# A change to a kernel

A Trainium2 kernel in raw Bass. Each change is traced through the code before it is run; then its result is given, and at the end why.

## The inputs

From the reference program:

~~~python
D_MODEL = 1024
BATCH = 1
SEQ = 512
DEPTH = 1
GDN_HEADS = 8
GDN_DK = 128
GDN_DV = 128
GDN_CONV = 4
GDN_CHUNK = 64
FOX_HEADS = 8
FOX_DH = 128
FOX_BLOCK = 128
D_FF = 4 * D_MODEL
EPS = 1e-6
GDN_QK_W = GDN_HEADS * GDN_DK
GDN_V_W = GDN_HEADS * GDN_DV
FOX_W = FOX_HEADS * FOX_DH
IN_SPLITS = (GDN_QK_W, GDN_QK_W, GDN_V_W, GDN_V_W, GDN_HEADS, GDN_HEADS,
             FOX_W, FOX_W, FOX_W, FOX_HEADS, D_MODEL, D_MODEL)
N_IN = sum(IN_SPLITS)
RET_HEADS = 4
RET_QK_DIM = 128
RET_V_DIM = 256
RET_CHUNK = 128
ATTN_Q_HEADS = 16
ATTN_KV_HEADS = 2
ATTN_HEAD_DIM = 64
WINDOW = 128
ATTN_BLOCK = 128
D_FF_2 = -(-8 * D_MODEL // (3 * 256)) * 256
ROPE_THETA = 10000.0
RET_QK = RET_HEADS * RET_QK_DIM
RET_V = RET_HEADS * RET_V_DIM
ATTN_Q = ATTN_Q_HEADS * ATTN_HEAD_DIM
ATTN_KV = ATTN_KV_HEADS * ATTN_HEAD_DIM
SPLITS = [RET_QK, RET_QK, RET_V, RET_V, ATTN_Q, ATTN_KV, ATTN_KV, D_MODEL, D_MODEL]
D_IN = sum(SPLITS)
_drawn_inputs = setup_inputs
def setup_inputs(seed=0):
    out = dict(first_inputs(seed))
    for name, value in second_inputs(seed + 1).items():
        if name != "x":
            out[name + "_2"] = value
    return out
def setup_inputs(seed=0):
    import zlib
    import numpy as np
    out = dict(_drawn_inputs(seed))
    spreads = {}
    factors = {'norm_mix_g': 3.9,
     'gdn_norm_g': 7.448,
     'fox_q_norm_g': 8.0,
     'fox_k_norm_g': 8.0,
     'norm_mlp_g': 2.804,
     'ln1_g_2': 5.96,
     'b_in_2': 3.689,
     'ret_norm_g_2': 24.643,
     'attn_sinks_2': 200.0,
     'ln2_g_2': 17.281,
     'lnf_g_2': 21.591}
    for name, (base, spread) in spreads.items():
        noise = np.random.default_rng([zlib.crc32(name.encode()), seed]).standard_normal(out[name].shape)
        drawn = base * np.exp(spread * noise) if base else spread * noise
        out[name] = __import__('jax').numpy.asarray(drawn.astype(out[name].dtype))
    for name, factor in factors.items():
        out[name] = (out[name] * factor).astype(out[name].dtype)
    return out
~~~

## The kernel

This version passes the check below. Parts that the changes do not touch are left out, as marked.

~~~python
from contextlib import ExitStack
import numpy as np
import concourse.bass as bass
from concourse import mybir
from concourse.alu_op_type import AluOpType as ALU
ACT = mybir.ActivationFunctionType
AX = mybir.AxisListType
F32 = mybir.dt.float32
F32R = mybir.dt.float32r
P = 128
T = 512
NT = T // P
D = 1024
KT = D // P
EPS = 1e-6
HEADS = 8
LEVELS = 7
SCALE = float(P) ** -0.5
SLOTS = 4
STOP, DBGT = 0, 'a'
DVE_STEPS, LATE_STEPS = 28, 11
LEAD = 2
# ... lines 23 to 25 left out
def slab_order():
    order = []
    q, k, v, z = 0, D, 2 * D, 3 * D
    fq = 4 * D + 16
# ... lines 30 to 58 left out
class Phase:
    def __init__(self, n, iters, before=None):
# ... lines 61 to 71 left out
    def index(self, i, j):
        return self.first + i * self.n + j
# ... lines 74 to 88 left out
def program(nc, dram, out):
    order = slab_order()
    ph_heads = Phase(7, HEADS)
# ... lines 92 to 102 left out
    with ExitStack() as ctx:
# ... lines 104 to 126 left out
        u_lo = at("u_lo", [P, KT, T], 64 * KiB, F32R)
# ... lines 128 to 139 left out
        h_res = at("residual", [P, KT, T], 176 * KiB)
        small = Bump(196 * KiB, LIMIT)
        ident = small("ident", [P, P])
        ones = small("ones", [P, P])
        mhalf = small("minus_half", [P, 16])
# ... lines 145 to 149 left out
        r_col = small("r_col", [P, NT])
        head_gain = small("head_gain", [P, 3])
        ps = [ctx.enter_context(nc.psum_tensor(f"bank{n}", [P, T], F32)) for n in range(8)]
        bank_slab = ps[0:2]
        bA, bB, bC, bD, bE, bF = ps[2:8]
        sems = {}
        def sem(name):
            if name not in sems:
                sems[name] = ctx.enter_context(nc.semaphore(name))
            return sems[name]
        s_raw = [sem(f"slab_landed{s}") for s in range(SLOTS)]
        s_hi, s_lo, s_used = sem("slab_hi"), sem("slab_lo"), sem("slab_used")
        s_taken = sem("slab_taken")
# ... lines 163 to 173 left out
        def load_slab(sp, ph, i, j):
            wait_slab(sp, s_lo, ph, i, j)
            s = ph.slot(j)
            src = dram["slabs"][bass.ds(ph.index(i, j), 1), :, :].rearrange("a p n -> (a p) n")
            sp.dma_start(raw[s][:].rearrange("p k c -> p (k c)"), src).then_inc(s_raw[s], 16)
        def split_hi(act, ph, i, j):
            s = ph.slot(j)
            wait_slab(act, s_used, ph, i, j)
            act.wait_ge(s_raw[s], ph.landed(i, j))
            act.copy(w_hi[s][:], raw[s][:]).then_inc(s_hi, 1)
# ... lines 184 to 188 left out
        def slab_products(pe, ph, i, j, bank, x_hi, x_lo, ks=range(KT), n_k=KT):
# ... lines 190 to 192 left out
            for k in ks:
# ... lines 194 to 196 left out
                mm = pe.matmul(bank, w_lo[s][:, k, :], x_hi[:, k, :], start=False, stop=last)
            if ks[-1] == n_k - 1:
                mm.then_inc(s_used, 1)
        Q_G, Q_LF, Q_LFPREV, Q_GCUM, Q_BETA, Q_BEG, Q_EGL = range(7)
        NQ = 7
        head = Bump(112 * KiB, 196 * KiB)
        table = head("table", [P, HEADS, NQ, NT])
        conv_w = head("conv_w", [P, HEADS, 12])
        upper = head("upper", [P, P])
        level_mask = head("level_mask", [P, LEVELS, P])
        neg_mask = head("neg_mask", [P, P])
        h_small = head("h_small", [P, NQ, NT])
        h_conv = head("h_conv", [P, 12])
        rawq = [head(f"raw_qkv{n}", [P, 3 + T]) for n in range(3)]
        raw_z, raw_fq, raw_fk, raw_fv = [head(f"raw_{n}", [P, T]) for n in ("z", "fq", "fk", "fv")]
        cq, ck, cv, sz = [head(n, [P, T]) for n in ("cq", "ck", "cv", "silu_z")]
        ssc, rsc = head("ssc", [P, 16]), head("rsc", [P, 16])
        cols = head("cols", [P, 6, NT])
# ... lines 215 to 229 left out
        fqt, fkt, fvt = [head(f"fox_{n}", [P, T]) for n in ("q", "k", "v")]
        cumr = head("cum_row", [P, T])
        sb_, pr, pt = head("logits", [P, T]), head("probs", [P, T]), head("probs_t", [P, T])
# ... lines 233 to 256 stand in the diff
        def run(tokens, stages, slab, evac):
            for tok in tokens:
                if is_slab(tok):
                    if slab:
                        slab(*slab_part(tok))
                elif is_evac(tok):
                    if evac:
                        evac(int(tok[1:]))
                elif tok in stages:
# ... lines 266 to 272 stand in the diff
        class Steps:
            def __init__(self, eng, s):
                self.eng, self.sem, self.n, self.base = eng, s, 0, None
            def value(self):
                return self.n if self.base is None else self.base + self.n
            def __call__(self, ins):
                self.n += 1
                ins.then_inc(self.sem, 1)
                self.eng.wait_ge(self.sem, self.value())
            def rounds(self, start, per, c):
                self.base, self.n = start + c * per, 0
# ... lines 284 to 298 stand in the diff
            if n > 0:
                act.wait_ge(sem("h_new"), (n - 1) * KT + m + 1)
            act.activation(u_hi[:, m, :], h_res[:, m, :], ACT.Copy, scale=gains[:, n, m:m + 1])\
                .then_inc(sem("u_hi"), 1)
        def part_lo(dve, n, m):
            dve.wait_ge(sem("u_hi"), n * KT + m + 1)
            dve.scalar_tensor_tensor(out=u_lo[:, m, :], in0=h_res[:, m, :], scalar=gains[:, n, m:m + 1],
                                     in1=u_hi[:, m, :].bitcast(F32), op0=ALU.mult, op1=ALU.subtract)\
                .then_inc(sem("u_lo"), 1)
        def residual_add(dve, bank, m, count=True):
            ins = dve.tensor_tensor(h_res[:, m, :], h_res[:, m, :], bank[:], ALU.add)
            ins.then_inc(sem("h_new") if count else sem("h_part"), 1)
        def norm_pool_scale(pool, n):
            pool.wait_ge(sem("norm_ms"), n + 1)
            pool.tensor_tensor(r_col[:], ms_col[:], mhalf[:, 0:NT], ALU.pow).then_inc(sem("norm_pool"), 1)
            pool.wait_ge(sem("norm_pool"), 2 * n + 1)
# ... lines 315 to 322 stand in the diff
            pe.wait_ge(sem("norm_pool"), 2 * n + 2)
            pe.matmul(bF[:], ones[:], r_diag[:].rearrange("p n c -> p (n c)"), start=True, stop=True)\
                .then_inc(sem("norm_ps"), 1)
        def norm_dve(dve, n):
            dve.wait_ge(sem("norm_ps"), 2 * n + 1)
            dve.tensor_scalar(ms_col[:], bF[:, 0:NT], 1.0 / D, EPS, ALU.mult, ALU.add).then_inc(sem("norm_ms"), 1)
        def norm_dve_row(dve, n):
            dve.wait_ge(sem("norm_ps"), 2 * n + 2)
            dve.tensor_copy(r_row[:], bF[:]).then_inc(sem("norm_row"), 1)
# ... lines 332 to 369 left out
        def merge_dve(dve, ph, rnd, bias=None):
# ... lines 371 to 404 left out
                    pe.wait_ge(sem("h_new"), (n - 1) * KT + m - 1)
# ... lines 406 to 423 left out
                    dve.wait_ge(sem("ld_x"), 32)
# ... lines 425 to 447 left out
                        pe.wait_ge(sem("h_new"), KT + j - 9) if is_last(i) else \
# ... lines 449 to 451 left out
                            pe.wait_ge(sem("u_lo"), 2 * KT)
                            pe.wait_ge(sem("h_new"), KT)
# ... lines 454 to 552 left out
        R_DEST = [r_q, r_k, r_v[0], r_v[1], a_q[0], a_q[1], r_g[0], r_g[1]]
# ... lines 554 to 567 left out
        O_BANK = [bC, bC, bE, bE]
# ... lines 569 to 576 left out
                            pe.wait_ge(sem("u_lo"), 3 * KT)
                            pe.wait_ge(sem("h_new"), 2 * KT)
# ... lines 579 to 745 left out
        def ret_dve(dve, step):
# ... lines 747 to 754 left out
            def per_round(tokens, ph, i, c):
# ... lines 756 to 838 left out
                def yo():
                    dve.wait_ge(sem("gn_ps"), 3 * c + 3)
                    for e in range(2):
                        ins = dve.scalar_tensor_tensor(out=y_r[e][:], in0=y_r[e][:], scalar=hg[:, e:e + 1], in1=bA[:],
# ... lines 843 to 848 left out
                    for e in range(2):
                        dst = br_a[:, bass.ds(2 * c + e, 1), :].rearrange("p a t -> p (a t)")
                        dve.tensor_tensor(dst, y_r[e][:], gn_th[e], ALU.mult).then_inc(sem("ret_out"), 1)
                def logits(u):
# ... lines 853 to 858 left out
                    for lo, hi, bank in ((P, 2 * P, x_), (2 * P, 4 * P, x_), (4 * P, 6 * P, y_), (6 * P, 8 * P, y_)):
                        ins = dve.scalar_tensor_tensor(out=flat[:, lo:hi], in0=bank[:, lo % 512:lo % 512 + hi - lo],
# ... lines 861 to 872 left out
                def ev(a_):
                    dve.wait_ge(sem("att_ps"), 2 * c + a_ + 1)
                    dst = br_b[:, bass.ds(2 * c + a_, 1), :].rearrange("p a t -> p (a t)")
# ... lines 876 to 895 left out
        def ret_pool(pool):
            def per_round(tokens, ph, i, c):
                def slab(j, t):
                    if t == 0:
                        split_lo(pool, ph, i, j + LEAD)
                def rs():
                    pool.wait_ge(sem("gn_ms"), c + 1)
                    pool.tensor_tensor(grs[:], gsc[:], mhalf[:, 0:NT], ALU.pow).then_inc(sem("gn_scale"), 1)
                    pool.wait_ge(sem("gn_scale"), 2 * c + 1)
                    pool.tensor_tensor(r_diag[:], over_tiles(ident[:]), over_cols(grs[:]), ALU.mult)\
                        .then_inc(sem("gn_scale"), 1)
                def probs(u):
                    pool.wait_ge(sem("att_inv"), 4 * c + u + 1)
                    pool.tensor_tensor(pr2[u % 2][:], pr2[u % 2][:],
                                       rd2[:].unsqueeze(2).to_broadcast([P, NT, 2 * P]), ALU.mult)\
                        .then_inc(sem("probs2"), 1)
                stages = {"rs": rs}
                for u in range(4):
                    stages[f"L{u}"] = lambda u=u: probs(u)
                run(tokens, stages, slab, None)
# ... lines 916 to 918 left out
            return (sem("h_new"), 3 * KT + m + 1) if p == 2 else (sem("ffn_part"), 8 * p + m + 1)
# ... lines 920 to 924 left out
                            pe.wait_ge(sem("u_lo"), 4 * KT)
                            pe.wait_ge(sem("h_new"), 3 * KT)
# ... lines 927 to 1077 left out
        def _(sp):
            h_view = dram["x_t"].rearrange("(k p) t -> p k t", p=P)
            for name, dst, src in (
# ... lines 1081 to 1092 stand in the diff
            for ph in phases[:{1: 1, 2: 2, 3: 4, 4: 6}.get(STOP, 99)]:
                if ph is ph_mlp:
                    sp.wait_ge(sem("branch_taken"), 2 * KT + 1)
                    for name, dst in TAB2:
                        sp.dma_start(dst[:], dram[name]).then_inc(sem("ld_tab2"), 16)
                if ph is ph_out1:
                    sp.wait_ge(sem("branches_done"), 1)
                    sp.dma_start(h_res[:], h_view).then_inc(sem("ld_x"), 16)
                start = 1 if ph is ph_heads else 0
                if ph.iters - start > 1:
                    with sp.Fori(start, ph.iters) as i:
# ... lines 1104 to 1109 left out
            for j in range(LEAD):
                load_slab(sp, last, last.iters, j)
            if STOP:
                DBG = {1: DBGT and {"a": br_a, "b": br_b}[DBGT][:], 4: DBGT and {"a": br_a, "b": br_b}[DBGT][:], 2: m_hi[:].bitcast(F32), 3: h_res[:]}[STOP]
                sp.wait_ge(sem("dbg"), 1)
                sp.dma_start(out.rearrange("(k p) t -> p k t", p=P), DBG).then_inc(sem("stored"), 16)
                sp.wait_ge(sem("stored"), 16)
                return
            for m in range(KT):
                sp.wait_ge(sem("result"), m + 1)
                sp.dma_start(out[m * P:(m + 1) * P, :], h_res[:, m, :]).then_inc(sem("stored"), 16)
# ... lines 1121 to 1141 stand in the diff
                    mm = pe.matmul(out_[:, c], lhs[:, c], rhs[:, c], start=start, stop=stop)
                return mm
            def transposes(out_, in_, n=NT):
                for k in range(n):
                    c = slice(k * P, (k + 1) * P)
                    mm = pe.transpose(out_[:, c], in_[:, c], ident[:])
                return mm
            def head_round(tokens, i, c):
                def slab(j, t):
                    bank = bank_slab[HEAD_BANK[j]]
# ... lines 1152 to 1159 stand in the diff
                        pe.wait_ge(sem("nmax"), 4 * c + 4)
                    for x in range(4):
                        pe.wait_ge(sem("sq"), 4 * i + x + 1)
                        for n in range(NT):
# ... lines 1164 to 1169 stand in the diff
                    transposes(bD, raw_fv).then_inc(sem("fvt_ps"), 1)
                def rows():
                    pe.wait_ge(sem("diag"), 5 * c + 1)
                    pe.matmul(bB[:], ones[:], d_g[:], start=True, stop=True).then_inc(sem("row_ps"), 1)
                    pe.wait_ge(sem("diag"), 5 * c + 2)
                    pe.matmul(bC[:], ones[:], d_b[:], start=True, stop=True).then_inc(sem("row_ps"), 1)
                    pe.wait_ge(sem("diag"), 5 * c + 3)
                    pe.matmul(bA[:], ones[:], d_q[:], start=True, stop=True).then_inc(sem("row_ps"), 1)
                def frows():
                    pe.wait_ge(sem("diag"), 5 * c + 4)
                    pe.matmul(bE[:], ones[:], d_rk[:], start=True, stop=True).then_inc(sem("fox_rows_ps"), 1)
                    pe.wait_ge(sem("diag"), 5 * c + 5)
                    pe.wait_ge(sem("fvt"), c + 1)
                    pe.matmul(bD[:], ones[:], d_cum[:], start=True, stop=True).then_inc(sem("fox_rows_ps"), 1)
                def tkv():
                    pe.wait_ge(sem("dif"), c + 1)
# ... lines 1186 to 1194 stand in the diff
                    pe.wait_ge(sem("kv_scaled"), 2 * c + 2)
                    pe.wait_ge(sem("z0"), c + 1)
                    transposes(bC, zi).then_inc(sem("x0_ps"), 1)
                def level_y(l):
# ... lines 1199 to 1204 left out
                    tiles(bA, atm[l % 2], xi).then_inc(sem("y_ps"), 1)
# ... lines 1206 to 1214 left out
                def vk():
# ... lines 1216 to 1218 left out
                def rec(n):
# ... lines 1220 to 1230 left out
                    mm = pe.matmul(bC[:, c_], vn[:], att[:, c_], start=False, stop=True)
# ... lines 1232 to 1235 left out
                def osq():
                    pe.wait_ge(sem("o_read"), 2 * c + 1)
                    for n in range(NT):
                        mm = pe.matmul(bA[:, n:n + 1], osq_[:, n * P:(n + 1) * P], ones[:, 0:1], start=True, stop=True)
                    mm.then_inc(sem("o_norm_ps"), 1)
                def orow():
# ... lines 1242 to 1256 left out
                def outs(i_):
                    pe.wait_ge(sem("pt"), 4 * c + i_ + 1)
                    if i_ == 0:
                        pe.wait_ge(s_taken, 7 * c + 7)
                    for j in range(i_ + 1):
                        mm = pe.matmul(bF[:, i_ * P:(i_ + 1) * P], fvt[:, j * P:(j + 1) * P], pt[:, j * P:(j + 1) * P],
# ... lines 1263 to 1269 stand in the diff
                    stages[f"X{l}"] = lambda l=l: level_x(l)
                for n in range(NT):
                    stages[f"r{n}"] = lambda n=n: rec(n)
# ... lines 1273 to 1275 left out
                run(tokens, stages, slab, None)
            head_rounds(pe, head_round)
# ... lines 1278 to 1303 stand in the diff
                    else:
                        act.wait_ge(s_taken, 7 * c + 7)
                    if x == 2:
                        act.wait_ge(sem("silu"), 4 * i + 1)
                    act.activation(th[x][:], (cq, ck, cv, raw_z)[x][:], ACT.Tanh, scale=0.5)\
                        .then_inc(sem("tanh"), 1)
                def squares(pair):
                    for x in (2 * pair, 2 * pair + 1):
                        if pair == 0:
                            act.wait_ge(sem("silu"), 4 * i + x + 1)
                        else:
                            act.wait_ge(s_taken, 7 * i + 5)
                        act.activation(sq[x][:], (cq, ck, raw_fq, raw_fk)[x][:], ACT.Square).then_inc(sem("sq"), 1)
                def fq_():
                    act.activation(fqt[:], raw_fq[:], ACT.Copy, scale=head_gain[:, 1:2]).then_inc(sem("fq"), 1)
                def fvt_():
                    act.wait_ge(sem("fvt_ps"), c + 1)
                    act.copy(fvt[:], bD[:]).then_inc(sem("fvt"), 1)
                def rows():
                    act.wait_ge(sem("row_ps"), 3 * c + 1)
                    act.activation(e_g[:], bB[:], ACT.Exp).then_inc(sem("eg"), 1)
                def dif():
                    act.wait_ge(sem("dif"), c + 1)
                    act.activation(dt_[:], dt_[:], ACT.Exp).then_inc(sem("edif"), 1)
                def frows():
                    act.wait_ge(sem("fox_rows_ps"), 2 * c + 2)
                    act.copy(cumr[:], bD[:]).then_inc(sem("cumr"), 1)
                def xt():
# ... lines 1332 to 1336 left out
                def vk():
                    act.wait_ge(sem("val_kc_ps"), 2 * c + 1)
                    act.copy(vp[:], bA[:]).then_inc(sem("val"), 1)
                def osq():
                    act.wait_ge(sem("o_ps"), c + 1)
                    act.activation(osq_[:], bC[:], ACT.Square).then_inc(sem("o_read"), 1)
                    act.activation(on[:], bC[:], ACT.Copy, scale=head_gain[:, 0:1]).then_inc(sem("o_read"), 1)
                def probs(i_):
# ... lines 1345 to 1348 left out
                    act.activation(pr[:, 0:w], sb_[:, 0:w], ACT.Exp, bias=nmax[:, i_:i_ + 1],
                                   accum_out=lsum[:, i_:i_ + 1]).then_inc(sem("exp"), 1)
                def probs_t(i_):
# ... lines 1352 to 1358 stand in the diff
                for l in range(1, LEVELS):
                    stages[f"Y{l}"] = lambda l=l: level_y(l)
# ... lines 1361 to 1367 left out
        def _(dve):
            step = Steps(dve, sem("dve_step"))
            dve.memset(ones[:], 1.0)
            for n, name in enumerate(("gate_taken", "branch_taken", "merged")):
                dve.memset(rawq[n][:, 0:3], 0.0).then_inc(sem(name), 1)
            dve.wait_ge(sem("ld_small"), 80)
# ... lines 1374 to 1419 stand in the diff
                    dve.wait_ge(s_used, ph_heads.index(i, j) + 1)
                    if c is not None and j == 3:
                        dve.wait_ge(sem("fq"), c + 1)
# ... lines 1423 to 1443 stand in the diff
                    dve.scalar_tensor_tensor(out=dst[:], in0=th[x][:], scalar=1.0, in1=src[:], op0=ALU.add,
                                             op1=ALU.mult).then_inc(sem("silu"), 1)
                def cols_():
                    dve.wait_ge(sem("ssq_ps"), i + 1)
                    dve.tensor_scalar(ssc[:, 0:8], bD[:, 0:8], 4 * EPS, None, ALU.add)
                    dve.tensor_scalar(ssc[:, 8:16], bD[:, 8:16], 1.0 / P, EPS, ALU.mult, ALU.add)\
                        .then_inc(sem("ssc"), 1)
                    step(dve.tensor_scalar(h_small[:].rearrange("p q n -> p (q n)"),
                                           table[:, bass.ds(i, 1), :, :].rearrange("p a q n -> p (a q n)"),
# ... lines 1453 to 1461 left out
                        .then_inc(sem("cols"), 1)
                    dve.wait_ge(sem("cols"), i + 1)
                def dif():
                    dve.wait_ge(sem("eg"), c + 1)
                    step(dve.tensor_tensor(c4(dt_[:]), c4(bB[:]), over_cols(h_small[:, Q_GCUM, :]), ALU.subtract))
                    dve.tensor_scalar(dt_[:], dt_[:], 0.0, None, ALU.min).then_inc(sem("dif"), 1)
                    dve.tensor_scalar(dec[:], e_g[:, P - 1:T:P], 1.0, None, ALU.mult)
                def dt():
# ... lines 1470 to 1476 left out
                    dve.tensor_tensor(e_g[:], bA[:], e_g[:], ALU.mult).then_inc(sem("decays"), 1)
                    dve.wait_ge(sem("decays"), 2 * c + 2)
                    step(dve.tensor_tensor(qdec[:], e_g[:], cq[:], ALU.mult))
                def frows():
# ... lines 1481 to 1483 left out
                def tkv():
                    dve.wait_ge(sem("tk_tv_ps"), 2 * c + 1)
                    dve.tensor_tensor(c4(kp[:]), c4(bB[:]), over_cols(cols[:, C_KB, :]), ALU.mult)
                    dve.tensor_tensor(c4(kd[:]), c4(bB[:]), over_cols(cols[:, C_KD, :]), ALU.mult)\
                        .then_inc(sem("kv_scaled"), 1)
# ... lines 1489 to 1497 stand in the diff
                    dve.wait_ge(sem("atm"), 7 * c + 1)
                    dve.tensor_tensor(c4(zi[:]), over_tiles(ident[:]), c4(atm[0][:]), ALU.subtract)\
                        .then_inc(sem("z0"), 1)
                def level_x(l):
                    if l < LEVELS - 1:
                        dve.wait_ge(sem("xy_ps"), 5 * c + l)
                        dve.tensor_tensor(xi[:], xi[:], bB[:], ALU.subtract).then_inc(sem("x_new"), 1)
                    dve.wait_ge(sem("zy_ps"), 6 * c + l)
                    dve.tensor_tensor(zi[:], zi[:], bC[:], ALU.subtract).then_inc(sem("z_new"), 1)
                def vk():
                    dve.wait_ge(sem("val_kc_ps"), 2 * c + 2)
                    dve.tensor_copy(kp[:], bB[:]).then_inc(sem("kc"), 1)
# ... lines 1510 to 1522 left out
                def osq():
                    dve.wait_ge(sem("o_norm_ps"), 2 * c + 1)
                    dve.tensor_scalar(osc[:], bA[:, 0:NT], 1.0 / P, EPS, ALU.mult, ALU.add).then_inc(sem("osc"), 1)
                def orow():
# ... lines 1527 to 1531 left out
                def logits(i_):
# ... lines 1533 to 1538 left out
                    step(dve.tensor_tensor(sb_[:, i_ * P:w], sb_[:, i_ * P:w], neg_mask[:], ALU.add))
# ... lines 1540 to 1546 left out
                        .then_inc(sem("probs"), 1)
                def outs(i_):
                    if i_ == NT - 1:
# ... lines 1550 to 1561 stand in the diff
                    stages[f"r{n}"] = lambda n=n: rec(n)
                    stages[f"S{n}"] = lambda n=n: logits(n)
                    stages[f"P{n}"] = lambda n=n: probs(n)
# ... lines 1565 to 1585 stand in the diff
                    if t == 0:
                        split_lo(pool, ph_heads, i, j + LEAD)
                def cols_():
                    pool.wait_ge(sem("ssc"), i + 1)
                    pool.tensor_tensor(rsc[:], ssc[:], mhalf[:], ALU.pow).then_inc(sem("rsc"), 1)
                def diag():
                    pool.wait_ge(sem("cols"), c + 1)
                    for dst, mat, col in ((d_g, upper, h_small[:, Q_G, :]), (d_b, ident, cols[:, C_BK, :]),
                                          (d_q, ident, cols[:, C_RQ, :]), (d_rk, ident, rsc[:, 12:16])):
                        pool.tensor_tensor(c4(dst[:]), over_tiles(mat[:]), over_cols(col), ALU.mult)\
# ... lines 1596 to 1605 left out
                        pool.wait_ge(sem("z0"), c + 1)
# ... lines 1607 to 1610 left out
                def osq():
# ... lines 1612 to 1691 left out
def kernel(**inputs):
# ... lines 1693 to 1696 left out
    dram = {name: nc.dram_tensor(name, a.shape, mybir.dt.from_np(a.dtype), kind="ExternalInput").ap()
# ... lines 1698 to 1702 left out
~~~

## The check

Each version is built for the chip and then run in the instruction-level simulator with its race detector on. The run must end, and the outputs must be finite and agree with the reference within bounds. A version can fail by a data race, a semaphore race, a deadlock, NaN or inf, wrong values, a read of memory that it has not written, or a refusal by the build. The simulator fills memory that was never written with NaN and refuses most reads of bytes that still belong to an earlier tile. The race detector takes semaphore waits and drains, with what follows from them, as order. Queue order serves between TensorE's matmuls and transposes, except in the row-tile case below; on another engine it does not order a compute instruction's write after an earlier compute instruction's read, whatever the distance. It also counts as data races, when nothing orders them, two engines on one PSUM bank and 32-partition quadrant, reads included; two matmuls from different row tiles of one tiling mode into one bank and quadrant; and two Pool instructions in which different Q7 cores both read or both write the same 16 partitions, the cores being counted from each operand's start partition. A wait on an engine's compute instruction covers its earlier compute instructions. Most reads of SBUF or PSUM bytes last written under another tensor's name are refused, padding included.

## Change 1, to the kernel above

~~~diff
--- before.py
+++ after.py
@@ -233,24 +233,29 @@
         nmax, lsum, rsum = [head(n, [P, NT]) for n in ("neg_max", "row_sum", "inv_sum")]
         osc, ors = head("osc", [P, NT]), head("ors", [P, NT])
         pre = Bump(80 * KiB, 112 * KiB)
+        x_sq = [pre(f"x_squares{k}", [P, T]) for k in range(KT)]
         w_gates = pre("w_gates", [P, KT, 24])
         gate_rows = pre("gate_rows", [P, 3, HEADS])
         gt = pre("gates_tok", [P, NT, 24])
         y2, sp2, e2 = [pre(f"tok_{n}", [P, 2 * HEADS, NT]) for n in ("y", "softplus", "e")]
         t8, gtot = [pre(f"tok_{n}", [P, HEADS, NT]) for n in ("tanh", "gtot")]
         ORDER = """th3 fq diag fvt s0.0 s0.1 s0.2 sl3 s0.3 rows dif s0.4 s0.5 frows s0.6 s0.7 s1.0 e0 dt s1.1 s1.2 s1.3
-                   tkv S0 s1.4 kkqk E0 P0 s1.5 s1.6 s1.7 z0 T0 s2.0 e1 s2.1 xt S1 s2.2 Y1 E1 s2.3 s2.4 O0 X1
-                   P1 s2.5 Y2 T1 s2.6 s2.7 X2 S2 s3.0 e2 Y3 E2 s3.1 s3.2 O1 X3 P2 cv0 s3.3 th0 Y4 s3.4 T2 s3.5 X4 S3 cv1
-                   s3.6 Y5 th1 E3 s3.7 O2 s4.0 e3 X5 P3 sl0 s4.1 s4.2 Y6 cv2 T3 s4.3 s4.4 X6 th2 s4.5 s4.6 s4.7
-                   vk s5.0 e4 O3 r0 sl1 s5.1 s5.2 r1 sl2 s5.3 s5.4 r2 s5.5 s5.6 r3 s5.7 s6.0 e5
-                   osq sq0 sq1 s6.1 s6.2 s6.3 s6.4 ssq s6.5 orow s6.6 s6.7 cols e6""".split()
-        LATE = {"cv0", "cv1", "cv2", "th0", "th1", "th2", "sl0", "sl1", "sl2", "sq0", "sq1", "ssq", "cols"}
+                   tkv S0 s1.4 kk E0 P0 s1.5 s1.6 qk s1.7 z0 T0 s2.0 e1 s2.1 xt S1 s2.2 Y1 E1 s2.3 s2.4 O0 X1
+                   P1 cv0.0 s2.5 Y2 T1 s2.6 s2.7 cv0.1 X2 S2 s3.0 e2 Y3 E2 cv0.2 s3.1 s3.2 O1 X3 P2 cv0.3 s3.3 Y4
+                   s3.4 T2 th0 cv1.0 s3.5 X4 S3 cv1.1 s3.6 Y5 E3 cv1.2 s3.7 O2 X5 P3 s4.0 e3 cv1.3 s4.1 Y6 sl0 th1
+                   s4.2 T3 s4.3 X6 cv2.0 s4.4 s4.5 vk cv2.1 s4.6 O3 sl1 s4.7 r0 s5.0 e4 sq0 cv2.2 s5.1 r1 cv2.3 s5.2
+                   s5.3 r2 th2 s5.4 s5.5 r3 s5.6 sl2 sq1 s5.7 s6.0 e5 s6.1 osq s6.2 s6.3 s6.4 ssq s6.5 orow
+                   s6.6 s6.7 e6 cols""".split()
+        LATE = {"cv0.0", "cv0.1", "cv0.2", "cv0.3", "cv1.0", "cv1.1", "cv1.2", "cv1.3", "cv2.0", "cv2.1", "cv2.2", "cv2.3",
+                "th0", "th1", "th2", "sl0", "sl1", "sl2", "sq0", "sq1", "ssq", "cols"}
         def is_slab(tok):
             return tok[0] == "s" and tok[1].isdigit()
         def is_evac(tok):
             return tok[0] == "e" and tok[1].isdigit()
         FINE = [t for t in ORDER if not is_slab(t) and not is_evac(t) and t not in LATE]
-        SLAB_ONLY = [t for t in ORDER if is_slab(t) or is_evac(t) or t in LATE]
+        FIRST = [t for t in ORDER if is_slab(t) or is_evac(t) or t in LATE]
+        FIRST.insert(FIRST.index("e1") + 1, "gates1")
+        FIRST.insert(FIRST.index("e3") + 1, "gates2")
         def slab_part(tok):
             j, t = tok[1:].split(".")
             return int(j), int(t)
@@ -266,7 +271,7 @@
                     stages[tok]()
         HEAD_BANK = [0, 1, 0, 1, 0, 1, 0]
         def head_rounds(eng, per_round):
-            per_round(SLAB_ONLY, 0, None)
+            per_round(FIRST, 0, None)
             with eng.Fori(1, HEADS) as i:
                 per_round(ORDER, i, i - 1)
             per_round(FINE, None, HEADS - 1)
@@ -284,15 +289,14 @@
             def straight(self, value):
                 self.base, self.n = None, value
         def norm_pool_square(pool, n, m):
-            if n > 0:
-                pool.wait_ge(sem("h_new"), (n - 1) * KT + m + 1)
+            pool.wait_ge(sem("h_new"), (n - 1) * KT + m + 1)
             if m == 0:
                 pool.tensor_tensor(sq_sum[:], h_res[:, 0, :], h_res[:, 0, :], ALU.mult).then_inc(sem("norm_sum"), 1)
                 return
-            pool.wait_ge(sem("norm_sum"), n * KT + m)
+            pool.wait_ge(sem("norm_sum"), (n - 1) * KT + m)
             pool.tensor_tensor(r_diag[:].rearrange("p n c -> p (n c)"), h_res[:, m, :], h_res[:, m, :],
                                ALU.mult).then_inc(sem("norm_sq"), 1)
-            pool.wait_ge(sem("norm_sq"), n * (KT - 1) + m)
+            pool.wait_ge(sem("norm_sq"), (n - 1) * (KT - 1) + m)
             pool.tensor_tensor(sq_sum[:], sq_sum[:], r_diag[:].rearrange("p n c -> p (n c)"), ALU.add)\
                 .then_inc(sem("norm_sum"), 1)
         def part_hi(act, n, m):
@@ -315,8 +319,16 @@
             pool.tensor_tensor(r_diag[:], over_tiles(ident[:]), over_cols(r_col[:]), ALU.mult)\
                 .then_inc(sem("norm_pool"), 1)
         def norm_pe(pe, n):
-            pe.wait_ge(sem("norm_sum"), (n + 1) * KT)
+            if n > 0:
+                pe.wait_ge(sem("norm_sum"), n * KT)
             for t in range(NT):
+                if n == 0:
+                    for k in range(KT):
+                        if t == 0:
+                            pe.wait_ge(sem("x_sq"), k + 1)
+                        mm = pe.matmul(bF[:, t:t + 1], x_sq[k][:, t * P:(t + 1) * P], ones[:, 0:1],
+                                       start=k == 0, stop=k == KT - 1)
+                    continue
                 mm = pe.matmul(bF[:, t:t + 1], sq_sum[:, t * P:(t + 1) * P], ones[:, 0:1], start=True, stop=True)
             mm.then_inc(sem("norm_ps"), 1)
         def norm_pe_row(pe, n):
@@ -1081,12 +1093,14 @@
                 ("ld_x", h_res[:], h_view),
                 ("ld_small", gains[:], dram["gains"]), ("ld_small", head_gain[:], dram["head_gain"]),
                 ("ld_small", ident[:], dram["ident"]), ("ld_small", w_gates[:], dram["w_gates"]),
-                ("ld_small", gate_rows[:], dram["gate_rows"].to_broadcast([P, 3, HEADS])),
-                ("ld_head", upper[:], dram["upper"]), ("ld_head", level_mask[:], dram["level_mask"]),
-                ("ld_head", neg_mask[:], dram["neg_mask"]), ("ld_head", conv_w[:], dram["conv_w"])):
+                ("ld_small", gate_rows[:], dram["gate_rows"].to_broadcast([P, 3, HEADS]))):
                 sp.dma_start(dst, src).then_inc(sem(name), 16)
             for j in range(ph_heads.n):
                 s = ph_heads.slot(j)
+                if j == SLOTS:
+                    for dst, src in ((upper, "upper"), (conv_w, "conv_w"), (level_mask, "level_mask"),
+                                     (neg_mask, "neg_mask")):
+                        sp.dma_start(dst[:], dram[src]).then_inc(sem("ld_head"), 16)
                 if j >= SLOTS:
                     sp.wait_ge(s_lo, j - SLOTS + 1)
                 sp.dma_start(raw[s][:].rearrange("p k c -> p (k c)"), dram["slabs"][j, :, :]).then_inc(s_raw[s], 16)
@@ -1121,21 +1135,14 @@
             sp.wait_ge(sem("stored"), 16 * KT)
         @block.tensor
         def _(pe):
+            pe.wait_ge(sem("setup_dve"), 1)
+            norm_pe(pe, 0)
             pe.wait_ge(sem("ld_x"), 16)
-            pe.wait_ge(sem("setup_dve"), 1)
             for n in range(NT):
                 for k in range(KT):
                     mm = pe.matmul(bA[:, 24 * n:24 * n + 24], h_res[:, k, n * P:(n + 1) * P], w_gates[:, k, :],
                                    start=k == 0, stop=k == KT - 1)
             mm.then_inc(sem("setup_ps"), 1)
-            norm_pe(pe, 0)
-            norm_pe_row(pe, 0)
-            pe.wait_ge(sem("setup_dve"), 3)
-            pe.wait_ge(sem("ld_head"), 64)
-            g_all = table[:, :, Q_G, :]
-            pe.matmul(bB[:, 0:HEADS * NT].rearrange("p (h n) -> p h n", n=NT), upper[:], g_all, start=True, stop=True)
-            pe.matmul(bC[:, 0:HEADS * NT].rearrange("p (h n) -> p h n", n=NT), ones[:], g_all, start=True, stop=True)\
-                .then_inc(sem("setup_ps"), 1)
             def tiles(out_, lhs, rhs, start=True, stop=True):
                 for n in range(NT):
                     c = slice(n * P, (n + 1) * P)
@@ -1152,8 +1159,10 @@
                     if t == 0:
                         if i is not None and not (isinstance(i, int) and i == 0 and j < 2):
                             pe.wait_ge(s_taken, ph_heads.index(i, j) - (1 if j == 0 else 2) + 1)
-                        if isinstance(i, int) and i == 0 and j == 0:
-                            pe.wait_ge(sem("u_lo"), KT)
+                    if isinstance(i, int) and i == 0 and j == 0:
+                        pe.wait_ge(sem("u_lo"), t + 1)
+                        if t == 4:
+                            norm_pe_row(pe, 0)
                     slab_products(pe, ph_heads, i, j, bank[:], u_hi, u_lo, ks=(t,))
                 def ssq():
                     if c is not None:
@@ -1164,6 +1173,14 @@
                             mm = pe.matmul(bD[:, 4 * x + n:4 * x + n + 1], sq[x][:, n * P:(n + 1) * P],
                                            ones[:, 0:1], start=True, stop=True)
                     mm.then_inc(sem("ssq_ps"), 1)
+                def gates2():
+                    pe.wait_ge(sem("setup_dve"), 3)
+                    pe.wait_ge(sem("ld_head"), 64)
+                    g_all = table[:, :, Q_G, :]
+                    pe.matmul(bB[:, 0:HEADS * NT].rearrange("p (h n) -> p h n", n=NT), upper[:], g_all,
+                              start=True, stop=True)
+                    pe.matmul(bC[:, 0:HEADS * NT].rearrange("p (h n) -> p h n", n=NT), ones[:], g_all,
+                              start=True, stop=True).then_inc(sem("setup_ps"), 1)
                 def fvt_():
                     pe.wait_ge(s_taken, 7 * c + 6)
                     pe.wait_ge(sem("ssc"), c + 1)
@@ -1186,9 +1203,10 @@
                     transposes(bB, ck).then_inc(sem("tk_tv_ps"), 1)
                     pe.wait_ge(sem("decays"), 2 * c + 1)
                     transposes(bC, cv).then_inc(sem("tk_tv_ps"), 1)
-                def kkqk():
+                def kk():
                     pe.wait_ge(sem("decays"), 2 * c + 2)
                     tiles(bA, ck, ck).then_inc(sem("kk_qk_ps"), 1)
+                def qk():
                     pe.wait_ge(sem("kv_scaled"), 2 * c + 1)
                     tiles(bB, ck, cq).then_inc(sem("kk_qk_ps"), 1)
                 def xt():
@@ -1263,7 +1281,7 @@
                                        start=j == 0, stop=j == i_)
                     if i_ == NT - 1:
                         mm.then_inc(sem("fo_ps"), 1)
-                stages = {"ssq": ssq, "fvt": fvt_, "rows": rows, "frows": frows, "tkv": tkv, "kkqk": kkqk, "xt": xt,
+                stages = {"gates2": gates2, "ssq": ssq, "fvt": fvt_, "rows": rows, "frows": frows, "tkv": tkv, "kk": kk, "qk": qk, "xt": xt,
                           "vk": vk, "osq": osq, "orow": orow}
                 for l in range(1, LEVELS):
                     stages[f"Y{l}"] = lambda l=l: level_y(l)
@@ -1278,26 +1296,30 @@
             REST_PE(pe, tiles, transposes)
         @block.scalar
         def _(act):
-            step = Steps(act, sem("act_step"))
-            for j in range(LEAD):
-                split_hi(act, ph_heads, 0, j)
             act.wait_ge(sem("ld_x"), 16)
+            for k in range(KT):
+                act.activation(x_sq[k][:], h_res[:, k, :], ACT.Square).then_inc(sem("x_sq"), 1)
+            split_hi(act, ph_heads, 0, 0)
             act.wait_ge(sem("ld_small"), 80)
             for k in range(KT):
                 part_hi(act, 0, k)
-            act.wait_ge(sem("setup_dve"), 2)
-            step(act.activation(e2[:], e2[:], ACT.Exp))
-            act.activation(sp2[:], e2[:], ACT.Ln, bias=1.0).then_inc(sem("setup_act"), 1)
-            act.activation(gate_rows[:, 1, :], gate_rows[:, 1, :], ACT.Exp).then_inc(sem("setup_act"), 1)
-            act.activation(t8[:], gt[:, :, 8:16].rearrange("p n h -> p h n"), ACT.Tanh, scale=0.5)\
-                .then_inc(sem("setup_act"), 1)
-            act.wait_ge(sem("setup_dve"), 4)
-            act.activation(table[:, :, Q_EGL, :], gtot[:], ACT.Exp).then_inc(sem("setup_act"), 1)
-            act.activation(t8[:], table[:, :, Q_GCUM, :], ACT.Exp).then_inc(sem("setup_act"), 1)
+            split_hi(act, ph_heads, 0, 1)
             def head_round(tokens, i, c):
                 def slab(j, t):
                     if t == 0:
                         split_hi(act, ph_heads, i, j + LEAD)
+                def gates1():
+                    act.wait_ge(sem("setup_dve"), 2)
+                    act.activation(e2[:], e2[:], ACT.Exp).then_inc(sem("act_step"), 1)
+                    act.wait_ge(sem("act_step"), 1)
+                    act.activation(sp2[:], e2[:], ACT.Ln, bias=1.0).then_inc(sem("setup_act"), 1)
+                    act.activation(gate_rows[:, 1, :], gate_rows[:, 1, :], ACT.Exp).then_inc(sem("setup_act"), 1)
+                    act.activation(t8[:], gt[:, :, 8:16].rearrange("p n h -> p h n"), ACT.Tanh, scale=0.5)\
+                        .then_inc(sem("setup_act"), 1)
+                def gates2():
+                    act.wait_ge(sem("setup_dve"), 4)
+                    act.activation(table[:, :, Q_EGL, :], gtot[:], ACT.Exp).then_inc(sem("setup_act"), 1)
+                    act.activation(t8[:], table[:, :, Q_GCUM, :], ACT.Exp).then_inc(sem("setup_act"), 1)
                 def tanh(x):
                     if x < 3:
                         act.wait_ge(sem("conv"), 3 * i + x + 1)
@@ -1352,7 +1374,7 @@
                     w = (i_ + 1) * P
                     act.wait_ge(sem("pt_ps"), 4 * c + i_ + 1)
                     act.copy(pt[:, 0:w], bE[:, 0:w]).then_inc(sem("pt"), 1)
-                stages = {"sq0": lambda: squares(0), "sq1": lambda: squares(1), "fq": fq_, "fvt": fvt_, "rows": rows, "dif": dif,
+                stages = {"gates1": gates1, "gates2": gates2, "sq0": lambda: squares(0), "sq1": lambda: squares(1), "fq": fq_, "fvt": fvt_, "rows": rows, "dif": dif,
                           "frows": frows, "xt": xt, "vk": vk, "osq": osq}
                 for x in range(4):
                     stages[f"th{x}"] = lambda x=x: tanh(x)
@@ -1374,46 +1396,14 @@
             step(dve.tensor_scalar(head_gain[:, 0:1], head_gain[:, 0:1], 0.5, None, ALU.mult))
             dve.tensor_tensor(w_gates[:], w_gates[:], gains[:, 0, :].unsqueeze(2).to_broadcast([P, KT, 24]),
                               ALU.mult).then_inc(sem("setup_dve"), 1)
-            dve.wait_ge(sem("ld_x"), 16)
+            norm_dve(dve, 0)
             for k in range(KT):
                 part_lo(dve, 0, k)
-            norm_dve(dve, 0)
             norm_dve_row(dve, 0)
-            dve.wait_ge(sem("setup_ps"), 1)
-            step(dve.tensor_tensor(gt[:], bA[:, 0:96].rearrange("p (n c) -> p n c", n=NT),
-                                   r_col[:].unsqueeze(2).to_broadcast([P, NT, 24]), ALU.mult))
-            def row(q):
-                return gate_rows[:, q, :].unsqueeze(2).to_broadcast([P, HEADS, NT])
-            def heads_of(c):
-                return gt[:, :, c:c + HEADS].rearrange("p n h -> p h n")
-            dve.tensor_tensor(y2[:, 0:HEADS, :], heads_of(0), row(0), ALU.add)
-            step(dve.tensor_tensor(y2[:, HEADS:, :], heads_of(16), row(2), ALU.add))
-            step(dve.tensor_scalar(y2[:, HEADS:, :], y2[:, HEADS:, :], -1.0, None, ALU.mult))
-            dve.scalar_tensor_tensor(out=e2[:], in0=y2[:], scalar=-1.0, in1=y2[:], op0=ALU.mult, op1=ALU.min)\
-                .then_inc(sem("setup_dve"), 1)
-            dve.wait_ge(sem("setup_act"), 1)
-            step(dve.scalar_tensor_tensor(out=sp2[:], in0=y2[:], scalar=0.0, in1=sp2[:], op0=ALU.max, op1=ALU.add))
-            dve.wait_ge(sem("setup_act"), 2)
-            dve.scalar_tensor_tensor(out=table[:, :, Q_G, :], in0=sp2[:, 0:HEADS, :], scalar=-1.0, in1=row(1),
-                                     op0=ALU.mult, op1=ALU.mult).then_inc(sem("setup_dve"), 1)
-            step(dve.tensor_scalar(table[:, :, Q_LF, :], sp2[:, HEADS:, :], -1.0, None, ALU.mult))
-            dve.wait_ge(sem("setup_act"), 3)
-            dve.tensor_scalar(table[:, :, Q_BETA, :], t8[:], 0.5, 0.5, ALU.mult, ALU.add)
-            step(dve.memset(table[:, :, Q_LFPREV, 0:1], 0.0))
-            for n in range(1, NT):
-                step(dve.tensor_tensor(table[:, :, Q_LFPREV, n:n + 1], table[:, :, Q_LFPREV, n - 1:n],
-                                       table[:, :, Q_LF, n - 1:n], ALU.add))
-            dve.wait_ge(sem("setup_ps"), 2)
-            step(dve.tensor_copy(table[:, :, Q_GCUM, :], bB[:, 0:HEADS * NT].rearrange("p (h n) -> p h n", n=NT)))
-            dve.tensor_tensor(gtot[:], bC[:, 0:HEADS * NT].rearrange("p (h n) -> p h n", n=NT),
-                              table[:, :, Q_GCUM, :], ALU.subtract).then_inc(sem("setup_dve"), 1)
-            dve.wait_ge(sem("setup_act"), 5)
-            step(dve.tensor_tensor(table[:, :, Q_BEG, :], t8[:], table[:, :, Q_BETA, :], ALU.mult))
-            dve.wait_ge(sem("ld_head"), 64)
-            dve_start = step.n
+            round0_end = []
             def head_round(tokens, i, c):
                 if c is not None:
-                    step.rounds(dve_start + LATE_STEPS, DVE_STEPS, c)
+                    step.rounds(round0_end[0], DVE_STEPS, c)
                 def evac(j):
                     dst = (rawq[0], rawq[1], rawq[2], raw_fq, raw_fk, raw_fv, raw_z)[j]
                     dst = dst[:, 3:3 + T] if j < 3 else dst[:]
@@ -1423,21 +1413,56 @@
                     if c is not None and j == 5:
                         dve.wait_ge(sem("fvt_ps"), c + 1)
                     dve.tensor_tensor(dst, bank_slab[HEAD_BANK[j]][:], r_row[:], ALU.mult).then_inc(s_taken, 1)
-                def conv(x):
-                    dve.wait_ge(s_taken, 7 * i + x + 1)
-                    if x == 0:
-                        step(dve.tensor_scalar(h_conv[:], conv_w[:, bass.ds(i, 1), :].rearrange("p a w -> p (a w)"),
-                                               1.0, None, ALU.mult))
+                def gates1():
+                    dve.wait_ge(sem("setup_ps"), 1)
+                    step(dve.tensor_tensor(gt[:], bA[:, 0:96].rearrange("p (n c) -> p n c", n=NT),
+                                           r_col[:].unsqueeze(2).to_broadcast([P, NT, 24]), ALU.mult))
+                    def row(q):
+                        return gate_rows[:, q, :].unsqueeze(2).to_broadcast([P, HEADS, NT])
+                    def heads_of(c):
+                        return gt[:, :, c:c + HEADS].rearrange("p n h -> p h n")
+                    dve.tensor_tensor(y2[:, 0:HEADS, :], heads_of(0), row(0), ALU.add)
+                    step(dve.tensor_tensor(y2[:, HEADS:, :], heads_of(16), row(2), ALU.add))
+                    step(dve.tensor_scalar(y2[:, HEADS:, :], y2[:, HEADS:, :], -1.0, None, ALU.mult))
+                    dve.scalar_tensor_tensor(out=e2[:], in0=y2[:], scalar=-1.0, in1=y2[:], op0=ALU.mult, op1=ALU.min)\
+                        .then_inc(sem("setup_dve"), 1)
+                    dve.wait_ge(sem("setup_act"), 1)
+                    step(dve.scalar_tensor_tensor(out=sp2[:], in0=y2[:], scalar=0.0, in1=sp2[:], op0=ALU.max, op1=ALU.add))
+                    dve.wait_ge(sem("setup_act"), 2)
+                    dve.scalar_tensor_tensor(out=table[:, :, Q_G, :], in0=sp2[:, 0:HEADS, :], scalar=-1.0, in1=row(1),
+                                             op0=ALU.mult, op1=ALU.mult).then_inc(sem("setup_dve"), 1)
+                    step(dve.tensor_scalar(table[:, :, Q_LF, :], sp2[:, HEADS:, :], -1.0, None, ALU.mult))
+                    dve.wait_ge(sem("setup_act"), 3)
+                    dve.tensor_scalar(table[:, :, Q_BETA, :], t8[:], 0.5, 0.5, ALU.mult, ALU.add)
+                    step(dve.memset(table[:, :, Q_LFPREV, 0:1], 0.0))
+                    for n in range(1, NT):
+                        step(dve.tensor_tensor(table[:, :, Q_LFPREV, n:n + 1], table[:, :, Q_LFPREV, n - 1:n],
+                                               table[:, :, Q_LF, n - 1:n], ALU.add))
+                def gates2():
+                    dve.wait_ge(sem("setup_ps"), 2)
+                    step(dve.tensor_copy(table[:, :, Q_GCUM, :], bB[:, 0:HEADS * NT].rearrange("p (h n) -> p h n", n=NT)))
+                    dve.tensor_tensor(gtot[:], bC[:, 0:HEADS * NT].rearrange("p (h n) -> p h n", n=NT),
+                                      table[:, :, Q_GCUM, :], ALU.subtract).then_inc(sem("setup_dve"), 1)
+                    dve.wait_ge(sem("setup_act"), 5)
+                    step(dve.tensor_tensor(table[:, :, Q_BEG, :], t8[:], table[:, :, Q_BETA, :], ALU.mult))
+                    dve.wait_ge(sem("ld_head"), 64)
+                def conv(x, w):
                     dst = (cq, ck, cv)[x]
-                    step(dve.tensor_scalar(dst[:], rawq[x][:, 0:T], h_conv[:, 4 * x:4 * x + 1], None, ALU.mult))
-                    for w in range(1, 4):
-                        ins = dve.scalar_tensor_tensor(out=dst[:], in0=rawq[x][:, w:w + T],
-                                                       scalar=h_conv[:, 4 * x + w:4 * x + w + 1], in1=dst[:],
-                                                       op0=ALU.mult, op1=ALU.add)
-                        if w < 3:
-                            step(ins)
-                        else:
-                            ins.then_inc(sem("conv"), 1)
+                    if w == 0:
+                        dve.wait_ge(s_taken, 7 * i + x + 1)
+                        if x == 0:
+                            step(dve.tensor_scalar(h_conv[:],
+                                                   conv_w[:, bass.ds(i, 1), :].rearrange("p a w -> p (a w)"),
+                                                   1.0, None, ALU.mult))
+                        step(dve.tensor_scalar(dst[:], rawq[x][:, 0:T], h_conv[:, 4 * x:4 * x + 1], None, ALU.mult))
+                        return
+                    ins = dve.scalar_tensor_tensor(out=dst[:], in0=rawq[x][:, w:w + T],
+                                                   scalar=h_conv[:, 4 * x + w:4 * x + w + 1], in1=dst[:],
+                                                   op0=ALU.mult, op1=ALU.add)
+                    if w < 3:
+                        step(ins)
+                    else:
+                        ins.then_inc(sem("conv"), 1)
                 def silu(x):
                     dve.wait_ge(sem("tanh"), 4 * (c if x == 3 else i) + x + 1)
                     src, dst = ((cq, cq), (ck, ck), (cv, cv), (raw_z, sz))[x]
@@ -1489,9 +1514,10 @@
                     dve.wait_ge(sem("tk_tv_ps"), 2 * c + 2)
                     dve.tensor_tensor(c4(vp[:]), c4(bC[:]), over_cols(cols[:, C_VB, :]), ALU.mult)\
                         .then_inc(sem("kv_scaled"), 1)
-                def kkqk():
+                def kk():
                     dve.wait_ge(sem("kk_qk_ps"), 2 * c + 1)
                     dve.tensor_tensor(a_t[:], bA[:], bdt[:], ALU.mult).then_inc(sem("masked"), 1)
+                def qk():
                     dve.wait_ge(sem("kk_qk_ps"), 2 * c + 2)
                     dve.tensor_tensor(att[:], bB[:], adt[:], ALU.mult).then_inc(sem("masked"), 1)
                 def z0():
@@ -1550,12 +1576,13 @@
                         dve.wait_ge(sem("fo_ps"), c + 1)
                         dve.tensor_scalar(br_b[:, bass.ds(c, 1), :].rearrange("p a t -> p (a t)"), bF[:], 1.0, None,
                                           ALU.mult).then_inc(sem("ob"), 1)
-                stages = {"cols": cols_, "dif": dif, "dt": dt, "frows": frows, "tkv": tkv, "kkqk": kkqk, "z0": z0,
+                stages = {"gates1": gates1, "gates2": gates2, "cols": cols_, "dif": dif, "dt": dt, "frows": frows, "tkv": tkv, "kk": kk, "qk": qk, "z0": z0,
                           "vk": vk, "osq": osq, "orow": orow}
                 for x in range(4):
                     stages[f"sl{x}"] = lambda x=x: silu(x)
-                    if x < 3:
-                        stages[f"cv{x}"] = lambda x=x: conv(x)
+                for x in range(3):
+                    for w in range(4):
+                        stages[f"cv{x}.{w}"] = lambda x=x, w=w: conv(x, w)
                 for l in range(1, LEVELS):
                     stages[f"X{l}"] = lambda l=l: level_x(l)
                 for n in range(NT):
@@ -1565,21 +1592,18 @@
                     stages[f"O{n}"] = lambda n=n: outs(n)
                 run(tokens, stages, None, evac)
                 if c is None:
-                    assert step.n == dve_start + LATE_STEPS, step.n - dve_start
+                    round0_end.append(step.n)
                 else:
                     assert step.n == DVE_STEPS - (LATE_STEPS if i is None else 0), step.n
             head_rounds(dve, head_round)
-            step.straight(dve_start + HEADS * DVE_STEPS)
+            step.straight(round0_end[0] + HEADS * DVE_STEPS - LATE_STEPS)
             REST_DVE(dve, step)
         @block.gpsimd
         def _(pool):
             pool.memset(mhalf[:], -0.5)
             for j in range(LEAD):
                 split_lo(pool, ph_heads, 0, j)
-            pool.wait_ge(sem("ld_x"), 16)
             pool.wait_ge(sem("ld_small"), 80)
-            for k in range(KT):
-                norm_pool_square(pool, 0, k)
             norm_pool_scale(pool, 0)
             def head_round(tokens, i, c):
                 def slab(j, t):
~~~

### Trace

1. The hunks, in order.
   - `x_sq`, eight [P, T] tiles, heads `pre` (80 to 112 KiB). `ORDER` splits conv into `cvX.W`, splits kkqk, and moves the late tokens. `FIRST` gains `gates1` after `e1` and `gates2` after `e3`.
   - `head_rounds` uses `FIRST`.
   - `norm_pool_square` indices shift by one n (`norm_sum`, `norm_sq`).
   - `norm_pe(0)` sums `x_sq` into bF.
   - SP: the four `ld_head` DMAs move behind slabs 0 to 3.
   - PE: norm first, then the gate matmul; the upper/ones matmuls go to `gates2`; `u_lo` is waited per k; `norm_pe_row` at t == 4; `kk`, `qk`.
   - ACT: squares, reordered splits, `gates1`, `gates2`.
   - DVE: setup becomes `gates1`/`gates2`, `round0_end`, `conv(x, w)`.
   - Pool: the setup squares go.

2. Space of `pre`. `x_sq` is 8 × 2 KiB = 16 KiB. The rest is 768 + 96 + 384 + 768 + 256 = 2272 bytes, so about 18.2 of 32 KiB is used. The bound holds with ample room.

3. Norm at n = 0. ACT waits `ld_x` 16 and writes `x_sq[k]` with `.then_inc(sem("x_sq"), 1)`. PE waits `k + 1` for each k at t = 0, reaching 8, so later t need no wait. Does PE read `ones` too early? `pe.wait_ge(sem("setup_dve"), 1)` stands first, and the memset of `ones` precedes that increment on DVE. `norm_ps` becomes 1, `norm_dve` reads bF[:, 0:4], Pool waits `norm_ms` 1 and raises `norm_pool` to 2. `norm_pe_row` waits 2 before overwriting bF, which puts it after the DVE read.

4. Does DVE read `h_res` without its removed `ld_x` wait? `part_lo` waits `u_hi`, raised by ACT after its own `ld_x` wait. The order follows from that semaphore.

5. Start-up deadlock? PE at s0.4 needs `norm_pool` 2. Pool first does `split_lo` for slabs 0 and 1, which needs ACT's two `split_hi`. ACT's second comes after the eight `part_hi`, none of which needs PE or Pool. SP stops at j = 4 for `s_lo` 1, which split_lo of slab 0 should give. `u_lo` t + 1 needs only `part_hi` and `norm_dve`; `norm_dve` needs PE's first block, already issued. No cycle appears.

6. Later norms. For n = 1, m = 0 raises `norm_sum` to 1; m = 1 waits 1, squares, waits `norm_sq` 0 + 1, adds; m = 7 waits 7 and ends at 8. `norm_pe(1)` waits 8. For n = 2, m = 1 waits 9 and `norm_sq` 8, matching 7 + 1. Counts agree.

7. Gate semaphores. `setup_dve` is 1 at w_gates, 2 at `e2`, 3 at Q_G, 4 at `gtot`; ACT waits 2 and 4, PE waits 3. `setup_act` gives 3 in gates1 and 5 in gates2. `setup_ps` is 1 from the bA matmul and 2 from bC. DVE's `r_col` read follows `norm_dve_row`, which waits `norm_ps` 2, behind Pool. In `FIRST` the printed PE stages besides gates2 use the slab banks, bF and bD, so bA, bB and bC are not contested.

8. Step counts. Late steps are 1 for h_conv, 3 × 3 for conv w = 0, 1, 2, and 1 printed in cols: 11, equal to `LATE_STEPS`. Round c starts at `round0_end + 28c`; the last has 17, giving `+ 8*28 - 11`, as `straight` is set.

9. Earlier conv in a loop trip. `cv0.0` now writes cq before s2.5. The last printed foreign reader is PE's `tiles(bB, ck, cq)`; DVE's `qk` waits `kk_qk_ps` 2c + 2 ahead of it. cv is transposed in `tkv`, and DVE waits `tk_tv_ps` 2c + 2 before `cv2.0`. Those overwrites are ordered.

10. The `ld_head` consumers. The removed DVE block ended in `dve.wait_ge(sem("ld_head"), 64)` before any head round; it now ends `gates2`. Who reads these tables before `gates2`? In `FIRST`, DVE meets e0, e1, gates1, `cv0.0`, `cv0.1`, e2, `cv0.2`, `cv0.3`, `cv1.0` and so on, then e3, gates2. `cv0.0` runs with i = 0: `dve.wait_ge(s_taken, 7 * i + x + 1)` is a wait for 1, DVE's own evacuation of slab 0. Then it reads `conv_w[:, bass.ds(i, 1), :]`. No `ld_head` wait has occurred on DVE.

11. Does another wait carry the order? e1 waits `s_used` 2, from PE slab products. PE's only printed `ld_head` wait is in its `gates2`, after e3. gates1 waits `setup_ps` 1 and `setup_act` 3; PE's part precedes the slabs. ACT's part follows `split_hi` of slab 4 (at s2.0, before e1), which waits `s_raw[0]` for the second time. SP issues slab 4 after the `conv_w` DMA, on the same queue. The Trainium skill, on DMA, states that completion is not FIFO per issuing engine and tells the author to wait on the first DMA's completion semaphore before issuing a dependent DMA. Its strongly ordered semaphore writes might still make the bytes physically land in time here, though none of the waits names `ld_head`.

12. Would the bytes be unwritten instead? The conv_w DMA is small, issued before slab 4, and slab 4 has landed before gates1 finishes. So the data very probably is there, and NaN or an unwritten read is unlikely. What remains is a DMA write of `conv_w` and a DVE read that no semaphore relates.

13. The other `ld_head` tables: `upper` in PE `gates2` waits 64. Pool's `diag` follows `cols`, which DVE raises after `gates2`. The masks are used in FINE stages. Only `conv_w` is read before an `ld_head` wait.

14. Weighing. Counts, banks and start-up close. The open access is DVE's first `cv0.0` read of `conv_w`, two evacuations ahead of its wait, on every schedule. The forecast is a reported data race between that DMA write and the Vector read. The residual chance of passing lies in the detector counting slab 4's later DMA completion as covering conv_w's.

Verdict before the run: it fails with a data race (chance of passing: 12 in 100).

### Result

The version failed with a data race.

~~~text
RaceCondition: Single-core race (core 0)
READ(minus_half_86) without proper synchronization with prior op WRITE(minus_half_86) which is Pool instruction #5, but this READ is only synchronized with Pool instructions through #4.
Prior Instruction I-9967 :  PL Memset out=[dt.float32@minus_half_86_set:[[16, 128], [1, 16]]] mode=Const constant=3204448256 
Current Instruction I-9974 :  PL TensorTensor wait:S[norm_ms]>=1 out=[dt.float32@r_col_92_set:[[4, 128], [1, 4]]] in=[dt.float32@ms_col_91_set:[[4, 128], [1, 4]], dt.float32@minus_half_86_set:[[16, 128], [1, 4]]] op=AluOpType.pow  update:S[norm_pool]++1
~~~

## Trying a fix

The message names Pool's memset of `mhalf`, its instruction #5, and the `pow` in `norm_pool_scale(pool, 0)`, synchronised with Pool only through #4. Before the change, eight `norm_pool_square(pool, 0, k)` calls waited on later Pool increments, which covered the memset. Their removal leaves only `norm_ms`, a DVE increment. Setting `mhalf` on DVE before `norm_dve` makes that wait sufficient and needs no semaphore. `e0` reads `r_row`, written in `norm_dve_row`, which itself ends in a wait for `norm_row` 1; the patch repeats that wait. The unguarded `conv_w` read of steps 10 to 12 also remains, so the patch puts the `ld_head` wait in `gates1`, ahead of `cv0.0`.

~~~diff
--- before.py
+++ after.py
@@ -1391,4 +1391,5 @@
             step = Steps(dve, sem("dve_step"))
             dve.memset(ones[:], 1.0)
+            dve.memset(mhalf[:], -0.5)
             for n, name in enumerate(("gate_taken", "branch_taken", "merged")):
                 dve.memset(rawq[n][:, 0:3], 0.0).then_inc(sem(name), 1)
@@ -1401,4 +1402,5 @@
                 part_lo(dve, 0, k)
             norm_dve_row(dve, 0)
+            dve.wait_ge(sem("norm_row"), 1)
             round0_end = []
             def head_round(tokens, i, c):
@@ -1439,4 +1441,5 @@
                         step(dve.tensor_tensor(table[:, :, Q_LFPREV, n:n + 1], table[:, :, Q_LFPREV, n - 1:n],
                                                table[:, :, Q_LF, n - 1:n], ALU.add))
+                    dve.wait_ge(sem("ld_head"), 64)
                 def gates2():
                     dve.wait_ge(sem("setup_ps"), 2)
@@ -1446,5 +1449,4 @@
                     dve.wait_ge(sem("setup_act"), 5)
                     step(dve.tensor_tensor(table[:, :, Q_BEG, :], t8[:], table[:, :, Q_BETA, :], ALU.mult))
-                    dve.wait_ge(sem("ld_head"), 64)
                 def conv(x, w):
                     dst = (cq, ck, cv)[x]
@@ -1601,5 +1603,4 @@
         @block.gpsimd
         def _(pool):
-            pool.memset(mhalf[:], -0.5)
             for j in range(LEAD):
                 split_lo(pool, ph_heads, 0, j)
~~~

`norm_ms` follows the DVE memset, so Pool's first `pow` is ordered. `norm_row` reaches 1 from the copy just issued, and SP issues the `ld_head` DMAs before its `s_lo` wait, so neither wait closes a cycle; no step count moves. The risk lies in the left-out lines: the moved conv and late stages may overwrite tiles or buffers with unprinted readers. That outweighs the added waits, yet the printed orders close. Chance of passing: 75 in 100.

The patched version passed the check.

The run confirms that `norm_ms` orders the DVE memset before Pool's `pow`, in the check; the patched version was not run on a chip. That move cures the fault. Neither the `norm_row` nor the `ld_head` hunk is shown to be needed. "eight" calls "waited" is false: with k = 0, n = 0 nothing waits, so seven did. "unguarded" omits `setup_act` 3, behind ACT's `s_raw[0]` wait.

## Why change 1 failed

The deciding rule comes from the check: outside TensorE, the order must come from waits and drains. Pool's queue order therefore does not place the read after the write. Before the change a second chain also protected these lines: `norm_pe` waited for `norm_sum` 8, so DVE's increment itself followed Pool. With the squares on ACT, that increment follows neither the memset nor any later Pool instruction.

On a chip (not run) harm is unlikely. Both operands cover 128 partitions, so each Q7 core reads what it wrote itself, two `split_lo` calls later. The Trainium skill, on GPSIMD, calls the queue strict FIFO per Q7 and warns about a different core's writes.

The trace in hindsight. The forecast before the run named a race but by a wrong cause: `conv_w` in steps 10 to 14. The patched version moves the `ld_head` wait ahead of `cv0.0`, so its pass does not tell whether that read was a fault.

Step 14, "The open access is DVE's first `cv0.0` read", is false as an account of what was open, since the `mhalf` read was open; step 13 speaks only of the `ld_head` tables. Step 12, "no semaphore relates", leaves out the chain that step 11 weighs: ACT's `split_hi` of slab 4 waits `s_raw[0]`, and DVE waits `setup_act` 3 from later ACT instructions before `cv0.0`. The check says a wait on an engine's compute instruction covers its earlier compute instructions, which says nothing of slab 4's DMA and SP's earlier `conv_w` DMA. On the chip, the Trainium skill's strongly ordered semaphore write supports that slab 4's completion covers `conv_w`'s, if both DMAs use all 16 engines.

Step 1 wrote "the setup squares go", but no later step listed the `norm_sum` waits lost. Step 3 followed `norm_ms` into Pool, and step 5 followed Pool's start-up, without asking who orders `mhalf`.

To carry over. When a block moves from one engine to another, list the old engine's own waits, and other engines' waits on its increments, that go with it. Check that each earlier write they covered, such as a memset without an increment, is still ordered before its reader by some wait, directly or through a chain, or by a drain. Between TensorE's matmuls and transposes queue order serves, except for two matmuls from different row tiles of one tiling mode into one bank and quadrant.
